# A change to a kernel

A Trainium2 kernel in Tile. Each change is traced through the code before it is run; then its result is given, and at the end why.

## The inputs

From the reference program:

~~~python
D_MODEL = 2048
BATCH = 1
SEQ = 512
DEPTH = 2
N_MIXERS = 2
N_FOX_LAYERS = (DEPTH + 1) // 2
N_RET_LAYERS = DEPTH // 2
FOX_HEAD_DIM = 128
FOX_HEADS = D_MODEL // FOX_HEAD_DIM
FOX_WIDTH = FOX_HEADS * FOX_HEAD_DIM
FOX_BLOCK = 128
FOX_IN_COLS = 4 * FOX_WIDTH + FOX_HEADS
RET_QK_DIM = 256
RET_HEADS = D_MODEL // RET_QK_DIM
RET_V_DIM = 2 * RET_QK_DIM
RET_QK_WIDTH = RET_HEADS * RET_QK_DIM
RET_V_WIDTH = RET_HEADS * RET_V_DIM
RET_CHUNK = 128
RET_IN_COLS = 2 * RET_QK_WIDTH + 2 * RET_V_WIDTH
ROPE_BASE = 10000.0
LN_EPS = 1e-5
GN_EPS = 1e-6
QK_EPS = 1e-6
DEEPNORM_ALPHA = (2.0 * DEPTH) ** 0.25
DEEPNORM_BETA = (8.0 * DEPTH) ** -0.25
kernel_name = "fox_retnet_interleaved_deepnorm"
_drawn_inputs = setup_inputs
def setup_inputs(seed: int = 0) -> dict:
    key = jax.random.key(seed)
    ks = jax.random.split(key, 10)
    std_in = D_MODEL ** -0.5
    fox_col_scale = jnp.ones((FOX_IN_COLS,), jnp.float32).at[2 * FOX_WIDTH:3 * FOX_WIDTH].set(DEEPNORM_BETA)
    ret_col_scale = jnp.ones((RET_IN_COLS,), jnp.float32).at[
        2 * RET_QK_WIDTH:2 * RET_QK_WIDTH + RET_V_WIDTH].set(DEEPNORM_BETA)
    x = jax.random.normal(ks[0], (BATCH, SEQ, D_MODEL), jnp.float32)
    fox_w_in = jax.random.normal(ks[1], (N_FOX_LAYERS, D_MODEL, FOX_IN_COLS), jnp.float32) * std_in * fox_col_scale
    fox_b_f = 3.0 + 0.5 * jax.random.normal(ks[2], (N_FOX_LAYERS, FOX_HEADS), jnp.float32)
    fox_q_gain = 1.0 + 0.02 * jax.random.normal(ks[3], (N_FOX_LAYERS, FOX_HEAD_DIM), jnp.float32)
    fox_k_gain = 1.0 + 0.02 * jax.random.normal(ks[4], (N_FOX_LAYERS, FOX_HEAD_DIM), jnp.float32)
    fox_w_out = (jax.random.normal(ks[5], (N_FOX_LAYERS, FOX_WIDTH, D_MODEL), jnp.float32)
                 * (FOX_WIDTH ** -0.5) * DEEPNORM_BETA)
    ret_w_in = jax.random.normal(ks[6], (N_RET_LAYERS, D_MODEL, RET_IN_COLS), jnp.float32) * std_in * ret_col_scale
    ret_w_out = (jax.random.normal(ks[7], (N_RET_LAYERS, RET_V_WIDTH, D_MODEL), jnp.float32)
                 * (RET_V_WIDTH ** -0.5) * DEEPNORM_BETA)
    ln_gain = 1.0 + 0.02 * jax.random.normal(ks[8], (DEPTH, D_MODEL), jnp.float32)
    ln_bias = 0.02 * jax.random.normal(ks[9], (DEPTH, D_MODEL), jnp.float32)
    return {"x": x, "fox_w_in": fox_w_in, "fox_b_f": fox_b_f, "fox_q_gain": fox_q_gain,
            "fox_k_gain": fox_k_gain, "fox_w_out": fox_w_out, "ret_w_in": ret_w_in,
            "ret_w_out": ret_w_out, "ln_gain": ln_gain, "ln_bias": ln_bias}
def setup_inputs(seed=0):
    import zlib
    import numpy as np
    out = dict(_drawn_inputs(seed))
    spreads = {}
    factors = {'fox_b_f': 55.256, 'fox_q_gain': 31.324, 'fox_k_gain': 87.062}
    for name, (base, spread) in spreads.items():
        noise = np.random.default_rng([zlib.crc32(name.encode()), seed]).standard_normal(out[name].shape)
        drawn = base * np.exp(spread * noise) if base else spread * noise
        out[name] = __import__('jax').numpy.asarray(drawn.astype(out[name].dtype))
    for name, factor in factors.items():
        out[name] = (out[name] * factor).astype(out[name].dtype)
    return out
~~~

## The kernel

This version passes the check below.

~~~python
from collections import deque
from contextlib import ExitStack
from functools import partial
import numpy as np
import concourse.bass as bass
import concourse.tile as tile
from concourse import mybir
from concourse.masks import make_identity, make_causal_mask
from concourse._compat import with_exitstack
F32 = mybir.dt.float32
F32R = mybir.dt.float32r
I32 = mybir.dt.int32
AF = mybir.ActivationFunctionType
ALU = mybir.AluOpType
AX = mybir.AxisListType
P = 128
D = 2048
S = 512
KT = D // P
ST = S // P
FH = 16
RH = 8
LN_EPS = 1e-5
GN_EPS = 1e-6
QK_EPS = 1e-6
ALPHA = 4.0 ** 0.25
FOX_SCALE = P ** -0.5
NEG = -1e30
@with_exitstack
def trunk(ctx: ExitStack, tc: tile.TileContext, xT, x, fw_in, fb_f, columns, fw_out, rw_in, rw_out,
          ln_g, ln_b, rot, decay, out):
    nc = tc.nc
    pool = ctx.enter_context(tc.tile_pool(name="sb", bufs=1))
    psum = ctx.enter_context(tc.tile_pool(name="ps", bufs=1, space=bass.MemoryType.PSUM))
    dram = ctx.enter_context(tc.tile_pool(name="dr", bufs=1, space=bass.MemoryType.DRAM))
    def f32(t):
        return t.bitcast(F32)
    def sb8(name, dt=F32, bufs=1, tag=None):
        return pool.tile([P, 4, 512], dt, name=name, tag=tag or name, bufs=bufs)
    def sb2(name, dt=F32, bufs=2, tag=None):
        return pool.tile([P, 512], dt, name=name, tag=tag or name, bufs=bufs)
    def acc():
        return psum.tile([P, 512], F32, name="acc", tag="acc", bufs=5)
    def mmp():
        return psum.tile([P, 512], F32, name="mmp", tag="mmp", bufs=3)
    def trp():
        return mmp().rearrange("p (a b) -> p a b", a=4)
    ident = pool.tile([P, P], F32, name="ident")
    make_identity(nc, ident)
    causal = pool.tile([P, P], F32, name="causal")
    make_causal_mask(nc, causal, NEG)
    cols = pool.tile([P, 2 + 2 * KT], F32, name="cols")
    gq, gk = cols[:, 0:1], cols[:, 1:2]
    bf = pool.tile([FH, 1], F32, name="bf")
    pending = deque()
    def tick():
        if pending:
            piece = pending.popleft()
            if piece is not None:
                piece()
    def finish_pending():
        while pending:
            tick()
    def rsqrt(dst, src, n, scale, eps):
        v = pool.tile([P, n], F32, name="rsq_v", tag=f"rsq_v{n}", bufs=2)
        t = pool.tile([P, n], F32, name="rsq_t", tag=f"rsq_t{n}", bufs=2)
        nc.vector.tensor_scalar(v, src, scale, eps, op0=ALU.mult, op1=ALU.add)
        nc.vector.tensor_scalar(t.bitcast(I32), v.bitcast(I32), 1, None, op0=ALU.logical_shift_right)
        nc.vector.tensor_scalar(dst.bitcast(I32), t.bitcast(I32), -1.0, float(0x5F3759DF),
                                op0=ALU.mult, op1=ALU.add)
        for _ in range(3):
            nc.vector.tensor_mul(t, dst, dst)
            nc.vector.tensor_mul(t, t, v)
            nc.vector.tensor_scalar(t, t, -0.5, 1.5, op0=ALU.mult, op1=ALU.add)
            nc.vector.tensor_mul(dst, dst, t)
    def split(src, h, l):
        nc.scalar.activation(h, src, AF.Copy)
        nc.vector.tensor_sub(l, src, f32(h))
    def weights(parts, h=None, l=None):
        raw = pool.tile([P, 512], F32, name="w_raw", tag="w_raw", bufs=4)
        n = 0
        for w in parts:
            m = w.shape[1]
            nc.sync.dma_start(raw[:, n:n + m], w)
            n += m
        if h is None:
            h = pool.tile([P, 512], F32R, name="w_h", tag="w_h", bufs=3)
            l = pool.tile([P, 512], F32R, name="w_l", tag="w_l", bufs=3)
        split(raw, h, l)
        return h, l
    def mm3(ps, a, b, start, stop):
        nc.tensor.matmul(ps, a[0], b[0], start=start, stop=False)
        nc.tensor.matmul(ps, a[0], b[1], start=False, stop=False)
        nc.tensor.matmul(ps, a[1], b[0], start=False, stop=stop)
    def activations():
        return [pool.tile([P, KT, S], F32R, name=f"act_{i}", tag=f"act_{i}") for i in "hl"]
    act = activations()
    def load_x(k):
        raw = sb2("x_raw", tag="nat", bufs=4)
        nc.sync.dma_start(raw, xT[k * P:(k + 1) * P, :])
        split(raw, act[0][:, k], act[1][:, k])
        if k == 3:
            nc.sync.dma_start(cols, columns)
            nc.sync.dma_start(bf, fb_f.rearrange("a h -> h a"))
    def project_rows(src, cols, before=None, blocks=range(ST)):
        ps = [acc() for _ in blocks]
        for k in range(KT):
            if before is not None:
                before(k)
            w = weights([src[k * P:(k + 1) * P, c] for c in cols])
            for p, s in zip(ps, blocks):
                mm3(p, [t[:, k, s * P:(s + 1) * P] for t in act], w, k == 0, k == KT - 1)
            tick()
        return ps
    def project_cols(src, cols):
        ps = [acc() for _ in range(4)]
        for k in range(KT):
            w = weights([src[k * P:(k + 1) * P, c] for c in cols])
            for e in range(4):
                mm3(ps[e], [t[:, e * P:(e + 1) * P] for t in w], [t[:, k] for t in act], k == 0, k == KT - 1)
            tick()
        return ps
    z = pool.tile([P, ST, D], F32, name="z")
    def add_to_z(s, c, ps, first=False):
        zs = z[:, s, c * 512:(c + 1) * 512]
        if first:
            nc.vector.scalar_tensor_tensor(zs, zs, ALPHA, ps, op0=ALU.mult, op1=ALU.add)
        else:
            nc.vector.tensor_add(zs, zs, ps)
    def project_out(y, src, rows, first=False):
        n = y[0].shape[1]
        for c in range(4):
            ps = [acc() for _ in range(ST)]
            for k in range(n):
                w = weights([src[rows + k * P:rows + (k + 1) * P, c * 512:(c + 1) * 512]])
                for s in range(ST):
                    mm3(ps[s], [t[:, k, s * P:(s + 1) * P] for t in y], w, k == 0, k == n - 1)
                tick()
            for s in range(ST):
                add_to_z(s, c, ps[s], first)
    def project_out_last(y, src, rows, hold, finish):
        n = y[0].shape[1]
        for k in range(n):
            for c in range(4):
                weights([src[rows + k * P:rows + (k + 1) * P, c * 512:(c + 1) * 512]],
                        hold[k][0][:, c], hold[k][1][:, c])
        for s in range(ST):
            st = pool.tile([P, 4, 6], F32, name="ln_st", tag="ln_st", bufs=2)
            for c in range(4):
                ps = acc()
                for k in range(n):
                    mm3(ps, [t[:, k, s * P:(s + 1) * P] for t in y], [t[:, c] for t in hold[k]],
                        k == 0, k == n - 1)
                add_to_z(s, c, ps)
                nc.vector.bn_stats(st[:, c], z[:, s, c * 512:(c + 1) * 512])
            mv = pool.tile([P, 2], F32, name="ln_mv", tag="ln_mv", bufs=2)
            nc.vector.bn_aggr(mv, st)
            r = pool.tile([P, 1], F32, name="ln_r", tag="ln_r", bufs=2)
            rsqrt(r, mv[:, 1:2], 1, 1.0, LN_EPS)
            for c in range(4):
                finish(s, c, z[:, s, c * 512:(c + 1) * 512], mv[:, 0:1], r)
    def forget():
        ps = mmp()
        wf = pool.tile([P, KT, FH], F32, name="wf", tag="w_raw", bufs=4)
        nc.sync.dma_start(wf, fw_in[:, 4 * D:].rearrange("(k p) h -> p k h", p=P))
        wfh = pool.tile([P, KT, FH], F32R, name="wfh", tag="w_h", bufs=3)
        wfl = pool.tile([P, KT, FH], F32R, name="wfl", tag="w_l", bufs=3)
        split(wf, wfh, wfl)
        for k in range(KT):
            mm3(ps[:FH], (wfh[:, k], wfl[:, k]), [t[:, k] for t in act], k == 0, k == KT - 1)
        nf = lambda n, tag: sb2("fg_" + n, bufs=2, tag=tag)[:FH]
        f, a, u, c = nf("f", "y"), nf("a", "y"), nf("u", "p"), nf("c", "p")
        nc.scalar.activation(f, ps[:FH], AF.Identity, bias=bf)
        nc.scalar.activation(a, f, AF.Abs)
        nc.scalar.activation(a, a, AF.Exp, scale=-1.0)
        nc.vector.tensor_scalar(u, a, 1.0, None, op0=ALU.add)
        nc.scalar.activation(c, u, AF.Ln)
        nc.vector.tensor_scalar(u, u, -1.0, None, op0=ALU.add)
        nc.vector.tensor_sub(a, a, u)
        nc.vector.tensor_add(c, c, a)
        nc.vector.tensor_scalar(f, f, 0.0, None, op0=ALU.min)
        nc.vector.tensor_sub(c, f, c)
        o = u
        n = 1
        while n < S:
            nc.vector.tensor_copy(o[:, :n], c[:, :n])
            nc.vector.tensor_add(o[:, n:], c[:, n:], c[:, :S - n])
            c, o = o, c
            n *= 2
        rows = dram.tile([FH, S], F32, name="c_rows")
        nc.sync.dma_start(rows, c)
        ctok = pool.tile([P, ST, FH], F32, name="c_tok")
        def turn():
            ct = trp()
            for s in range(ST):
                nc.tensor.transpose(ct[:, s, :FH], c[:, s * P:(s + 1) * P], ident[:FH, :FH])
            nc.vector.tensor_copy(ctok, ct[:, :, :FH])
        pending.append(turn)
        return rows, ctok
    def normed(ps, gain, dst):
        ss = pool.tile([P, ST, 4], F32, name="rms_ss", tag="rms_ss", bufs=2)
        raw = [sb2("nat", bufs=4) for _ in range(ST)]
        for s in range(ST):
            nc.scalar.activation(raw[s], ps[s], AF.Copy)
        for s in range(ST):
            sq = sb2("sq", tag="tmp", bufs=2)
            nc.scalar.activation(sq, raw[s], AF.Square)
            nc.vector.reduce_sum(ss[:, s], sq.rearrange("p (h d) -> p h d", h=4), axis=AX.X)
        r = pool.tile([P, ST, 4], F32, name="rms_r", tag="rms_r", bufs=2)
        rsqrt(r.rearrange("p a b -> p (a b)"), ss.rearrange("p a b -> p (a b)"), 4 * ST, 1.0 / P, QK_EPS)
        for s in range(ST):
            v = raw[s].rearrange("p (h d) -> p h d", h=4)
            nc.vector.tensor_mul(v, v, r[:, s, :, None].to_broadcast([P, 4, P]))
        def turn(s):
            t = trp()
            for h in range(4):
                nc.tensor.transpose(t[:, h], raw[s][:, h * P:(h + 1) * P], ident)
            nc.vector.tensor_scalar(dst[:, :, s * P:(s + 1) * P], t, gain, None, op0=ALU.mult)
        pending.extend([None] * 5 + [partial(turn, s) for s in range(ST)])
    def fox_scores(heads, qT, kT, rows, ctok):
        pT = [sb8("pT", bufs=2) for _ in heads]
        cb, p = {}, {}
        def rows_of(i, q):
            head = heads[i]
            if q == 0:
                cb[i] = sb2("cb")
                nc.sync.dma_start(cb[i], rows[head:head + 1, :].to_broadcast([P, S]))
            j = head % 4
            n = (q + 1) * P
            ps = mmp()
            nc.tensor.matmul(ps[:, :n], qT[:, j, q * P:(q + 1) * P], kT[:, j, :n], start=True, stop=True)
            t = sb2("t", tag="tmp", bufs=2)
            nc.scalar.activation(t[:, :n], ps[:, :n], AF.Identity, scale=FOX_SCALE,
                                 bias=ctok[:, q, head:head + 1])
            nc.vector.tensor_sub(t[:, :n], t[:, :n], cb[i][:, :n])
            nc.vector.tensor_add(t[:, n - P:n], t[:, n - P:n], causal)
            m = pool.tile([P, 4], F32, name="sm", tag="sm", bufs=4)
            nc.vector.reduce_max(m[:, 0:1], t[:, :n], axis=AX.X)
            nc.vector.tensor_scalar(m[:, 1:2], m[:, 0:1], -1.0, None, op0=ALU.mult)
            p[i, q] = sb2("p")
            nc.scalar.activation(p[i, q][:, :n], t[:, :n], AF.Exp, bias=m[:, 1:2], accum_out=m[:, 2:3])
            nc.vector.reciprocal(m[:, 3:4], m[:, 2:3])
            nc.vector.tensor_scalar(p[i, q][:, :n], p[i, q][:, :n], m[:, 3:4], 0.5, op0=ALU.mult, op1=ALU.mult)
        def turn(i, q):
            tp = trp()
            for k in range(q + 1):
                nc.tensor.transpose(tp[:, k], p[i, q][:, k * P:(k + 1) * P], ident)
            nc.scalar.activation(pT[i][:, :q + 1, q * P:(q + 1) * P], tp[:, :q + 1], AF.Copy)
        steps = [(i, q) for i in range(len(heads)) for q in range(ST)]
        def step(n):
            if n >= 2:
                turn(*steps[n - 2])
            if n < len(steps):
                rows_of(*steps[n])
        pending.extend(partial(step, n) for n in range(len(steps) + 2))
        return pT
    def twice_silu(dst, ps):
        th = sb2("th", tag="tmp", bufs=2)
        nc.scalar.activation(th, ps, AF.Tanh, scale=0.5)
        nc.vector.scalar_tensor_tensor(dst, th, 1.0, ps, op0=ALU.add, op1=ALU.mult)
    def halves(i):
        t = pool.tile([P, 2, 2, S], F32R, name=f"y{i}", tag=f"y{i}")
        return t[:, 0], t[:, 1]
    def fox_group(g, prev):
        sl = lambda i: [slice(i * D + g * 512, i * D + (g + 1) * 512)]
        ps = project_rows(fw_in, sl(1), load_x if g == 0 else None)
        finish_pending()
        kT = sb8("kT", tag="qk_a")
        normed(ps, gk, kT)
        if g == 0:
            fox_group.c = forget()
        ps = project_rows(fw_in, sl(0))
        finish_pending()
        qT = sb8("qT", tag="qk_b")
        normed(ps, gq, qT)
        if g == 0:
            nc.sync.dma_start(z, x.rearrange("(s p) d -> p s d", p=P))
        pT = fox_scores([4 * g, 4 * g + 1], qT, kT, *fox_group.c)
        v = sb8("v")
        for s, ps in enumerate(project_rows(fw_in, sl(2))):
            nc.scalar.activation(v[:, s], ps, AF.Copy)
        sg = sb8("sg")
        for j, ps in enumerate(project_cols(fw_in, sl(3))):
            twice_silu(sg[:, j], ps)
        finish_pending()
        def head_out(j, pT, y):
            ps = mmp()
            for k in range(ST):
                nc.tensor.matmul(ps[:, k * P:], v[:, k, j * P:(j + 1) * P], pT[:, k, k * P:],
                                 start=k == 0, stop=k == ST - 1)
            t = sb2("y")
            nc.vector.tensor_mul(t, ps, sg[:, j])
            split(t, y[0][:, j % 2], y[1][:, j % 2])
        y0, y1 = halves(0), halves(1)
        def second():
            pT = fox_scores([4 * g + 2, 4 * g + 3], qT, kT, *fox_group.c)
            pending.extend([partial(head_out, 2, pT[0], y1), partial(head_out, 3, pT[1], y1)])
        if prev is None:
            head_out(0, pT[0], y0)
            head_out(1, pT[1], y0)
            second()
        else:
            pending.extend([None, partial(head_out, 0, pT[0], y0), partial(head_out, 1, pT[1], y0), second])
            project_out(prev, fw_out, g * 512 - 256)
        project_out(y0, fw_out, g * 512, g == 0)
        return y1
    y = None
    for g in range(4):
        y = fox_group(g, y)
    finish_pending()
    act = activations()
    def to_columns(s, c, zs, mean, r):
        nc.vector.tensor_scalar(zs, zs, mean, r, op0=ALU.subtract, op1=ALU.mult)
        def turn():
            ps = trp()
            for i in range(4):
                nc.tensor.transpose(ps[:, i], zs[:, i * P:(i + 1) * P], ident)
            t = sb2("hT", tag="nat", bufs=4).rearrange("p (i s) -> p i s", i=4)
            for i in range(4):
                k = c * 4 + i
                nc.scalar.activation(t[:, i], ps[:, i], AF.Identity, scale=cols[:, 2 + k:3 + k],
                                     bias=cols[:, 2 + KT + k:3 + KT + k])
            sl = (slice(None), slice(c * 4, c * 4 + 4), slice(s * P, (s + 1) * P))
            nc.scalar.activation(act[0][sl], t, AF.Copy)
            nc.gpsimd.tensor_sub(act[1][sl], t, f32(act[0][sl]))
        if s < 2:
            turn()
        else:
            pending.append(turn)
    hold = [[sb8("hold", F32R, tag=t, bufs=2 if t == "pT" else 1) for t in p] for p in (("qk_a", "qk_b"), ("pT", "pT"))]
    project_out_last(y, fw_out, 14 * P, hold, to_columns)
    cos = sb2("cos", tag="p")
    nc.sync.dma_start(cos, rot[0])
    sin = sb2("sin", tag="p")
    nc.sync.dma_start(sin, rot[1])
    def rotate(dst, t1, t2):
        a, b, c, d = (sb2("rope", bufs=4, tag="nat") for _ in range(4))
        nc.vector.tensor_mul(a, t1, cos)
        nc.vector.tensor_mul(b, t2, sin)
        nc.vector.tensor_mul(c, t1, sin)
        nc.vector.tensor_mul(d, t2, cos)
        nc.vector.tensor_sub(dst[:, 0], a, b)
        nc.vector.tensor_add(dst[:, 1], c, d)
    def finish_residual():
        for c in range(4):
            cs = slice(c * 512, (c + 1) * 512)
            g, b = sb2("ln_g", tag="y"), sb2("ln_b", tag="y")
            nc.sync.dma_start(g, ln_g[0:1, cs].to_broadcast([P, 512]))
            nc.sync.dma_start(b, ln_b[0:1, cs].to_broadcast([P, 512]))
            for s in range(ST):
                zs = z[:, s, cs]
                nc.vector.tensor_mul(zs, zs, g)
                nc.vector.tensor_add(zs, zs, b)
    def ret_head(h, prev):
        last = h == RH - 1
        v = sb8("v_h", F32R, tag="v"), sb8("v_l", F32R, tag="pT", bufs=2)
        inner = sb8("inner_h", F32R, tag="pT", bufs=2), sb8("inner_l", F32R, tag="sg")
        o = sb8("o", tag="qk_a")
        mv = pool.tile([P, ST, 2], F32, name="gn_mv", tag="gn_mv", bufs=2)
        def values(blocks=range(ST)):
            c0 = 2 * D + h * 512
            ps = project_rows(rw_in, [slice(c0, c0 + 512)], blocks=blocks)
            for s, p in zip(blocks, ps):
                split(p, v[0][:, s], v[1][:, s])
        def queries_keys():
            ps = project_cols(rw_in, [slice(D + h * 256, D + (h + 1) * 256), slice(h * 256, (h + 1) * 256)])
            finish_pending()
            raw = sb8("qk_raw", tag="qk_b")
            for i in range(4):
                nc.scalar.activation(raw[:, i], ps[i], AF.Copy)
            qk = sb8("qk", tag="qk_a")
            rotate(qk[:, 0:2], raw[:, 0], raw[:, 1])
            rotate(qk[:, 2:4], raw[:, 2], raw[:, 3])
            dec = sb2("dec", tag="cb")
            nc.sync.dma_start(dec, decay[h])
            def scores(k):
                n = S - k * P
                ps = mmp()
                for i in range(2):
                    nc.tensor.matmul(ps[:, :n], qk[:, i, k * P:(k + 1) * P], qk[:, 2 + i, k * P:],
                                     start=i == 0, stop=i == 1)
                t = sb2("in", tag="y")
                nc.vector.tensor_mul(t[:, :n], ps[:, :n], dec[:, :n])
                split(t[:, :n], inner[0][:, k, k * P:], inner[1][:, k, k * P:])
            pending.extend([None] * 4 + [partial(scores, k) for k in range(ST)])
        def mix(q):
            ps = mmp()
            for k in range(q + 1):
                mm3(ps, [t[:, k, q * P:(q + 1) * P] for t in inner], [t[:, k] for t in v], k == 0, k == q)
            nc.scalar.activation(o[:, q], ps, AF.Copy)
            st = pool.tile([P, 6], F32, name="gn_st", tag="gn_st", bufs=2)
            nc.vector.bn_stats(st, o[:, q])
            nc.vector.bn_aggr(mv[:, q], st)
        def norm():
            r = pool.tile([P, ST], F32, name="gn_r", tag="gn_r", bufs=2)
            var = pool.tile([P, ST], F32, name="gn_var", tag="gn_var", bufs=2)
            nc.vector.tensor_copy(var, mv[:, :, 1])
            rsqrt(r, var, ST, 1.0, GN_EPS)
            nc.vector.tensor_scalar(r, r, 0.5, None, op0=ALU.mult)
            for q in range(ST):
                nc.vector.tensor_scalar(o[:, q], o[:, q], mv[:, q, 0:1], r[:, q:q + 1],
                                        op0=ALU.subtract, op1=ALU.mult)
        if h == 0:
            values((0, 1))
            values((2, 3))
            queries_keys()
            finish_residual()
        else:
            queries_keys()
            values()
        pending.extend([partial(mix, q) for q in range(ST)] + [norm])
        if prev is not None and not last:
            project_out(prev, rw_out, (h - 1) * 512, h == 1)
        c0 = 4 * D + h * 512
        gate = project_rows(rw_in, [slice(c0, c0 + 512)])
        finish_pending()
        y = [sb8("ry", F32R, tag="pT", bufs=2) if last else sb8("ry", F32R, tag=f"y{i}") for i in range(2)]
        for q in range(ST):
            sg = sb2("rsg", tag="nat", bufs=4)
            twice_silu(sg, gate[q])
            nc.vector.tensor_mul(o[:, q], o[:, q], sg)
        def turn(q):
            t = trp()
            for i in range(4):
                nc.tensor.transpose(t[:, i], o[:, q, i * P:(i + 1) * P], ident)
            sl = (slice(None), slice(None), slice(q * P, (q + 1) * P))
            split(t, y[0][sl], y[1][sl])
        pending.extend([None, None] + [partial(turn, q) for q in range(ST)])
        if last:
            project_out(prev, rw_out, (h - 1) * 512)
        return y
    y = None
    for h in range(RH):
        y = ret_head(h, y)
    finish_pending()
    wh, wl = activations()
    g = sb8("ln_gain", tag="sg").rearrange("p a b -> p (a b)")
    b = sb8("ln_bias", tag="v").rearrange("p a b -> p (a b)")
    nc.sync.dma_start(g, ln_g[1:2, :].to_broadcast([P, D]))
    nc.sync.dma_start(b, ln_b[1:2, :].to_broadcast([P, D]))
    def store(s, c, zs, mean, r):
        cs = slice(c * 512, (c + 1) * 512)
        nc.vector.scalar_tensor_tensor(zs, zs, mean, g[:, cs], op0=ALU.subtract, op1=ALU.mult)
        nc.vector.scalar_tensor_tensor(zs, zs, r, b[:, cs], op0=ALU.mult, op1=ALU.add)
        nc.sync.dma_start(out[s * P:(s + 1) * P, cs], zs)
    hold = [(wh[:, 4 * k:4 * k + 4], wl[:, 4 * k:4 * k + 4]) for k in range(4)]
    project_out_last(y, rw_out, (RH - 1) * 512, hold, store)
def tables():
    freq = (10000.0 ** (-np.arange(0, 256, 2) / 256.0)).astype(np.float32)
    ang = freq[:, None] * np.arange(S, dtype=np.float32)[None, :]
    rot = np.stack([np.cos(ang.astype(np.float64)), np.sin(ang.astype(np.float64))]).astype(np.float32)
    lg = np.log1p(-np.exp2(-5.0 - np.arange(RH)))
    diff = np.arange(S)[None, :] - np.arange(P)[:, None]
    dec = np.where(diff >= 0, np.exp(np.maximum(diff, 0)[None] * lg[:, None, None]), 0.0) * 256 ** -0.5
    return rot, dec.astype(np.float32)
def kernel(x, fox_w_in, fox_b_f, fox_q_gain, fox_k_gain, fox_w_out, ret_w_in, ret_w_out, ln_gain, ln_bias):
    import concourse.bacc as bacc
    from concourse.bass_utils import run_bass_kernel_spmd
    rot, dec = tables()
    columns = [np.asarray(a).reshape(-1, P).T for a in (fox_q_gain, fox_k_gain, ln_gain[0], ln_bias[0])]
    columns = np.concatenate(columns, axis=1)
    arrays = {
        "xT": np.ascontiguousarray(np.asarray(x)[0].T), "x": np.asarray(x)[0],
        "fw_in": np.asarray(fox_w_in)[0], "fb_f": fox_b_f, "columns": columns,
        "fw_out": np.asarray(fox_w_out)[0], "rw_in": np.asarray(ret_w_in)[0], "rw_out": np.asarray(ret_w_out)[0],
        "ln_g": ln_gain, "ln_b": ln_bias, "rot": rot, "decay": dec,
    }
    arrays = {k: np.ascontiguousarray(v) for k, v in arrays.items()}
    nc = bacc.Bacc("TRN2", target_bir_lowering=False, num_devices=1)
    args = [nc.dram_tensor(f"in_{k}", v.shape, F32, kind="ExternalInput").ap() for k, v in arrays.items()]
    out = nc.dram_tensor("out", (S, D), F32, kind="ExternalOutput").ap()
    with tile.TileContext(nc) as tc:
        trunk(tc, *args, out)
    r = run_bass_kernel_spmd(nc, [{f"in_{k}": v for k, v in arrays.items()}], core_ids=[0])
    return r.results[0]["out"].reshape(1, S, D)
~~~

## The check

Each version is built for the chip and then run in the instruction-level simulator with its race detector on. The run must end, and the outputs must be finite and agree with the reference within bounds. A version can fail by a data race, a semaphore race, a deadlock, NaN or inf, wrong values, a read of memory that it has not written, or a refusal by the build. The simulator fills memory that was never written with NaN and refuses most reads of bytes that still belong to an earlier tile. Tile gives a tile its slot at its first write; tiles of one tag take their slots in the order in which the code first writes them, while other ready work may be reordered; a deadlock over slots is found when the kernel is built.

## Change 1, to the kernel above

~~~diff
--- before.py
+++ after.py
@@ -62,17 +62,19 @@
         while pending:
             tick()
     def rsqrt(dst, src, n, scale, eps):
-        v = pool.tile([P, n], F32, name="rsq_v", tag=f"rsq_v{n}", bufs=2)
+        h = pool.tile([P, n], F32, name="rsq_h", tag=f"rsq_h{n}", bufs=2)
         t = pool.tile([P, n], F32, name="rsq_t", tag=f"rsq_t{n}", bufs=2)
-        nc.vector.tensor_scalar(v, src, scale, eps, op0=ALU.mult, op1=ALU.add)
-        nc.vector.tensor_scalar(t.bitcast(I32), v.bitcast(I32), 1, None, op0=ALU.logical_shift_right)
-        nc.vector.tensor_scalar(dst.bitcast(I32), t.bitcast(I32), -1.0, float(0x5F3759DF),
+        nc.vector.tensor_scalar(h, src, 0.5 * scale, 0.5 * eps, op0=ALU.mult, op1=ALU.add)
+        nc.vector.tensor_scalar(t.bitcast(I32), h.bitcast(I32), 1, None, op0=ALU.logical_shift_right)
+        nc.vector.tensor_scalar(dst.bitcast(I32), t.bitcast(I32), -1.0, float(0x5EF759DF - 2 ** 31),
                                 op0=ALU.mult, op1=ALU.add)
         for _ in range(3):
-            nc.vector.tensor_mul(t, dst, dst)
-            nc.vector.tensor_mul(t, t, v)
-            nc.vector.tensor_scalar(t, t, -0.5, 1.5, op0=ALU.mult, op1=ALU.add)
-            nc.vector.tensor_mul(dst, dst, t)
+            if n == 1:
+                nc.vector.scalar_tensor_tensor(t, dst, dst, h, op0=ALU.mult, op1=ALU.mult)
+            else:
+                nc.vector.tensor_mul(t, dst, dst)
+                nc.vector.tensor_mul(t, t, h)
+            nc.vector.scalar_tensor_tensor(dst, t, 1.5, dst, op0=ALU.subtract, op1=ALU.mult)
     def split(src, h, l):
         nc.scalar.activation(h, src, AF.Copy)
         nc.vector.tensor_sub(l, src, f32(h))
@@ -102,12 +104,12 @@
         if k == 3:
             nc.sync.dma_start(cols, columns)
             nc.sync.dma_start(bf, fb_f.rearrange("a h -> h a"))
-    def project_rows(src, cols, before=None, blocks=range(ST)):
+    def project_rows(src, cols, before=None, blocks=range(ST), ready=()):
         ps = [acc() for _ in blocks]
         for k in range(KT):
             if before is not None:
                 before(k)
-            w = weights([src[k * P:(k + 1) * P, c] for c in cols])
+            w = ready[k] if k < len(ready) else weights([src[k * P:(k + 1) * P, c] for c in cols])
             for p, s in zip(ps, blocks):
                 mm3(p, [t[:, k, s * P:(s + 1) * P] for t in act], w, k == 0, k == KT - 1)
             tick()
@@ -127,24 +129,24 @@
             nc.vector.scalar_tensor_tensor(zs, zs, ALPHA, ps, op0=ALU.mult, op1=ALU.add)
         else:
             nc.vector.tensor_add(zs, zs, ps)
-    def project_out(y, src, rows, first=False):
+    def project_out(y, src, rows, first=False, blocks=range(ST)):
         n = y[0].shape[1]
         for c in range(4):
-            ps = [acc() for _ in range(ST)]
+            ps = [acc() for _ in blocks]
             for k in range(n):
                 w = weights([src[rows + k * P:rows + (k + 1) * P, c * 512:(c + 1) * 512]])
-                for s in range(ST):
-                    mm3(ps[s], [t[:, k, s * P:(s + 1) * P] for t in y], w, k == 0, k == n - 1)
+                for p, s in zip(ps, blocks):
+                    mm3(p, [t[:, k, s * P:(s + 1) * P] for t in y], w, k == 0, k == n - 1)
                 tick()
-            for s in range(ST):
-                add_to_z(s, c, ps[s], first)
-    def project_out_last(y, src, rows, hold, finish):
+            for p, s in zip(ps, blocks):
+                add_to_z(s, c, p, first)
+    def hold_weights(src, rows, hold):
+        for k, parts in enumerate(hold):
+            for c in range(4):
+                weights([src[rows + k * P:rows + (k + 1) * P, c * 512:(c + 1) * 512]], *(t[:, c] for t in parts))
+    def project_out_last(y, hold, finish, blocks=range(ST)):
         n = y[0].shape[1]
-        for k in range(n):
-            for c in range(4):
-                weights([src[rows + k * P:rows + (k + 1) * P, c * 512:(c + 1) * 512]],
-                        hold[k][0][:, c], hold[k][1][:, c])
-        for s in range(ST):
+        for s in blocks:
             st = pool.tile([P, 4, 6], F32, name="ln_st", tag="ln_st", bufs=2)
             for c in range(4):
                 ps = acc()
@@ -153,12 +155,9 @@
                         k == 0, k == n - 1)
                 add_to_z(s, c, ps)
                 nc.vector.bn_stats(st[:, c], z[:, s, c * 512:(c + 1) * 512])
-            mv = pool.tile([P, 2], F32, name="ln_mv", tag="ln_mv", bufs=2)
+            mv = pool.tile([P, 2], F32, name="ln_mv", tag="ln_mv", bufs=4)
             nc.vector.bn_aggr(mv, st)
-            r = pool.tile([P, 1], F32, name="ln_r", tag="ln_r", bufs=2)
-            rsqrt(r, mv[:, 1:2], 1, 1.0, LN_EPS)
-            for c in range(4):
-                finish(s, c, z[:, s, c * 512:(c + 1) * 512], mv[:, 0:1], r)
+            finish(s, mv)
     def forget():
         ps = mmp()
         wf = pool.tile([P, KT, FH], F32, name="wf", tag="w_raw", bufs=4)
@@ -279,56 +278,72 @@
         v = sb8("v")
         for s, ps in enumerate(project_rows(fw_in, sl(2))):
             nc.scalar.activation(v[:, s], ps, AF.Copy)
+        o = []
+        def mix(j, pT):
+            ps = mmp()
+            for k in range(ST):
+                nc.tensor.matmul(ps[:, k * P:], v[:, k, j * P:(j + 1) * P], pT[:, k, k * P:],
+                                 start=k == 0, stop=k == ST - 1)
+            return ps
+        def mixed(j):
+            o.append(sb2("o", tag="y"))
+            nc.scalar.activation(o[j], mix(j, pT[j]), AF.Copy)
+        pending.extend([partial(mixed, 0), partial(mixed, 1),
+                        lambda: pT.extend(fox_scores([4 * g + 2, 4 * g + 3], qT, kT, *fox_group.c))])
         sg = sb8("sg")
         for j, ps in enumerate(project_cols(fw_in, sl(3))):
             twice_silu(sg[:, j], ps)
         finish_pending()
-        def head_out(j, pT, y):
-            ps = mmp()
-            for k in range(ST):
-                nc.tensor.matmul(ps[:, k * P:], v[:, k, j * P:(j + 1) * P], pT[:, k, k * P:],
-                                 start=k == 0, stop=k == ST - 1)
+        def gated(j, o, y):
             t = sb2("y")
-            nc.vector.tensor_mul(t, ps, sg[:, j])
+            nc.vector.tensor_mul(t, o, sg[:, j])
             split(t, y[0][:, j % 2], y[1][:, j % 2])
         y0, y1 = halves(0), halves(1)
-        def second():
-            pT = fox_scores([4 * g + 2, 4 * g + 3], qT, kT, *fox_group.c)
-            pending.extend([partial(head_out, 2, pT[0], y1), partial(head_out, 3, pT[1], y1)])
-        if prev is None:
-            head_out(0, pT[0], y0)
-            head_out(1, pT[1], y0)
-            second()
-        else:
-            pending.extend([None, partial(head_out, 0, pT[0], y0), partial(head_out, 1, pT[1], y0), second])
+        for j in range(2):
+            gated(j, o[j], y0)
+        pending.extend(partial(lambda j: gated(j, mix(j, pT[j]), y1), j) for j in (2, 3))
+        if prev is not None:
             project_out(prev, fw_out, g * 512 - 256)
-        project_out(y0, fw_out, g * 512, g == 0)
-        return y1
+        if g < 3:
+            project_out(y0, fw_out, g * 512, g == 0)
+            return y1
+        finish_pending()
+        return y0, y1
     y = None
     for g in range(4):
         y = fox_group(g, y)
-    finish_pending()
+    y0, y1 = y
     act = activations()
-    def to_columns(s, c, zs, mean, r):
-        nc.vector.tensor_scalar(zs, zs, mean, r, op0=ALU.subtract, op1=ALU.mult)
-        def turn():
+    def to_columns(s, mv):
+        def turn(c):
+            zs = z[:, s, c * 512:(c + 1) * 512]
             ps = trp()
             for i in range(4):
                 nc.tensor.transpose(ps[:, i], zs[:, i * P:(i + 1) * P], ident)
             t = sb2("hT", tag="nat", bufs=4).rearrange("p (i s) -> p i s", i=4)
             for i in range(4):
                 k = c * 4 + i
-                nc.scalar.activation(t[:, i], ps[:, i], AF.Identity, scale=cols[:, 2 + k:3 + k],
-                                     bias=cols[:, 2 + KT + k:3 + KT + k])
+                g, b = cols[:, 2 + k:3 + k], cols[:, 2 + KT + k:3 + KT + k]
+                nc.scalar.activation(t[:, i], ps[:, i], AF.Identity, scale=g, bias=b)
             sl = (slice(None), slice(c * 4, c * 4 + 4), slice(s * P, (s + 1) * P))
             nc.scalar.activation(act[0][sl], t, AF.Copy)
             nc.gpsimd.tensor_sub(act[1][sl], t, f32(act[0][sl]))
-        if s < 2:
-            turn()
-        else:
-            pending.append(turn)
+        r = pool.tile([P, 1], F32, name="ln_r", tag="ln_r", bufs=2)
+        rsqrt(r, mv[:, 1:2], 1, 1.0, LN_EPS)
+        for c in range(4):
+            zs = z[:, s, c * 512:(c + 1) * 512]
+            nc.vector.tensor_scalar(zs, zs, mv[:, 0:1], r, op0=ALU.subtract, op1=ALU.mult)
+        pending.extend([None] * (2 - s % 2) + [partial(turn, c) for c in range(4)])
+    def value_columns(h):
+        return [slice(2 * D + h * 512, 2 * D + (h + 1) * 512)]
     hold = [[sb8("hold", F32R, tag=t, bufs=2 if t == "pT" else 1) for t in p] for p in (("qk_a", "qk_b"), ("pT", "pT"))]
-    project_out_last(y, fw_out, 14 * P, hold, to_columns)
+    hold_weights(fw_out, 14 * P, hold)
+    project_out(y0, fw_out, 12 * P, blocks=(0, 1))
+    project_out_last(y1, hold, to_columns, (0, 1))
+    project_out(y0, fw_out, 12 * P, blocks=(2, 3))
+    finish_pending()
+    ready = [weights([rw_in[k * P:(k + 1) * P, c] for c in value_columns(0)]) for k in range(3)]
+    project_out_last(y1, hold, to_columns, (2, 3))
     cos = sb2("cos", tag="p")
     nc.sync.dma_start(cos, rot[0])
     sin = sb2("sin", tag="p")
@@ -342,24 +357,25 @@
         nc.vector.tensor_sub(dst[:, 0], a, b)
         nc.vector.tensor_add(dst[:, 1], c, d)
     def finish_residual():
-        for c in range(4):
+        gb = {}
+        def part(c, s):
             cs = slice(c * 512, (c + 1) * 512)
-            g, b = sb2("ln_g", tag="y"), sb2("ln_b", tag="y")
-            nc.sync.dma_start(g, ln_g[0:1, cs].to_broadcast([P, 512]))
-            nc.sync.dma_start(b, ln_b[0:1, cs].to_broadcast([P, 512]))
-            for s in range(ST):
-                zs = z[:, s, cs]
-                nc.vector.tensor_mul(zs, zs, g)
-                nc.vector.tensor_add(zs, zs, b)
+            if s == 0:
+                gb[c] = sb2("ln_g", tag="y"), sb2("ln_b", tag="y")
+                for t, src in zip(gb[c], (ln_g, ln_b)):
+                    nc.sync.dma_start(t, src[0:1, cs].to_broadcast([P, 512]))
+            zs = z[:, s, cs]
+            nc.vector.tensor_mul(zs, zs, gb[c][0])
+            nc.vector.tensor_add(zs, zs, gb[c][1])
+        pending.extend(partial(part, c, s) for c in range(4) for s in range(ST))
     def ret_head(h, prev):
         last = h == RH - 1
         v = sb8("v_h", F32R, tag="v"), sb8("v_l", F32R, tag="pT", bufs=2)
         inner = sb8("inner_h", F32R, tag="pT", bufs=2), sb8("inner_l", F32R, tag="sg")
         o = sb8("o", tag="qk_a")
         mv = pool.tile([P, ST, 2], F32, name="gn_mv", tag="gn_mv", bufs=2)
-        def values(blocks=range(ST)):
-            c0 = 2 * D + h * 512
-            ps = project_rows(rw_in, [slice(c0, c0 + 512)], blocks=blocks)
+        def values(blocks=range(ST), ready=()):
+            ps = project_rows(rw_in, value_columns(h), blocks=blocks, ready=ready)
             for s, p in zip(blocks, ps):
                 split(p, v[0][:, s], v[1][:, s])
         def queries_keys():
@@ -368,21 +384,30 @@
             raw = sb8("qk_raw", tag="qk_b")
             for i in range(4):
                 nc.scalar.activation(raw[:, i], ps[i], AF.Copy)
-            qk = sb8("qk", tag="qk_a")
-            rotate(qk[:, 0:2], raw[:, 0], raw[:, 1])
-            rotate(qk[:, 2:4], raw[:, 2], raw[:, 3])
+            qk_l = sb8("qk_l", F32R, tag="qk_a")
+            qk = f32(qk_l)
+            qk_h = []
+            def turn(i):
+                rotate(qk[:, i:i + 2], raw[:, i], raw[:, i + 1])
+            def parts(i):
+                if i == 0:
+                    qk_h.append(sb8("qk_h", F32R, tag="qk_b"))
+                for j in (i, i + 1):
+                    split(qk[:, j], qk_h[0][:, j], qk_l[:, j])
             dec = sb2("dec", tag="cb")
             nc.sync.dma_start(dec, decay[h])
             def scores(k):
                 n = S - k * P
+                m = max(n, 256)
                 ps = mmp()
                 for i in range(2):
-                    nc.tensor.matmul(ps[:, :n], qk[:, i, k * P:(k + 1) * P], qk[:, 2 + i, k * P:],
-                                     start=i == 0, stop=i == 1)
+                    mm3(ps[:, :m], [t[:, i, k * P:(k + 1) * P] for t in (qk_h[0], qk_l)],
+                        [t[:, 2 + i, S - m:] for t in (qk_h[0], qk_l)], i == 0, i == 1)
                 t = sb2("in", tag="y")
-                nc.vector.tensor_mul(t[:, :n], ps[:, :n], dec[:, :n])
+                nc.vector.tensor_mul(t[:, :n], ps[:, m - n:m], dec[:, :n])
                 split(t[:, :n], inner[0][:, k, k * P:], inner[1][:, k, k * P:])
-            pending.extend([None] * 4 + [partial(scores, k) for k in range(ST)])
+            pending.extend([partial(turn, 0), None, partial(turn, 2), None, partial(parts, 0), partial(parts, 2), None, None]
+                           + [partial(scores, k) for k in range(ST)])
         def mix(q):
             ps = mmp()
             for k in range(q + 1):
@@ -401,10 +426,11 @@
                 nc.vector.tensor_scalar(o[:, q], o[:, q], mv[:, q, 0:1], r[:, q:q + 1],
                                         op0=ALU.subtract, op1=ALU.mult)
         if h == 0:
-            values((0, 1))
+            values((0, 1), ready)
+            finish_pending()
             values((2, 3))
+            finish_residual()
             queries_keys()
-            finish_residual()
         else:
             queries_keys()
             values()
@@ -438,13 +464,22 @@
     b = sb8("ln_bias", tag="v").rearrange("p a b -> p (a b)")
     nc.sync.dma_start(g, ln_g[1:2, :].to_broadcast([P, D]))
     nc.sync.dma_start(b, ln_b[1:2, :].to_broadcast([P, D]))
-    def store(s, c, zs, mean, r):
-        cs = slice(c * 512, (c + 1) * 512)
-        nc.vector.scalar_tensor_tensor(zs, zs, mean, g[:, cs], op0=ALU.subtract, op1=ALU.mult)
-        nc.vector.scalar_tensor_tensor(zs, zs, r, b[:, cs], op0=ALU.mult, op1=ALU.add)
-        nc.sync.dma_start(out[s * P:(s + 1) * P, cs], zs)
+    def store(s, mv):
+        r = pool.tile([P, 1], F32, name="ln_r", tag="ln_r", bufs=2)
+        rsqrt(r, mv[:, 1:2], 1, 1.0, LN_EPS)
+        for c in range(4):
+            cs = slice(c * 512, (c + 1) * 512)
+            zs = z[:, s, cs]
+            nc.vector.scalar_tensor_tensor(zs, zs, mv[:, 0:1], g[:, cs], op0=ALU.subtract, op1=ALU.mult)
+            if s < ST - 1:
+                nc.scalar.activation(zs, zs, AF.Copy, scale=r)
+                nc.gpsimd.tensor_add(zs, zs, b[:, cs])
+            else:
+                nc.vector.scalar_tensor_tensor(zs, zs, r, b[:, cs], op0=ALU.mult, op1=ALU.add)
+            nc.sync.dma_start(out[s * P:(s + 1) * P, cs], zs)
     hold = [(wh[:, 4 * k:4 * k + 4], wl[:, 4 * k:4 * k + 4]) for k in range(4)]
-    project_out_last(y, rw_out, (RH - 1) * 512, hold, store)
+    hold_weights(rw_out, (RH - 1) * 512, hold)
+    project_out_last(y, hold, store)
 def tables():
     freq = (10000.0 ** (-np.arange(0, 256, 2) / 256.0)).astype(np.float32)
     ang = freq[:, None] * np.arange(S, dtype=np.float32)[None, :]
~~~

### Trace

1. The hunks in order.
 - `rsqrt`: tag `rsq_h{n}` replaces `rsq_v{n}`, there is a new magic constant, and `scalar_tensor_tensor` steps do the refinement.
 - `project_rows` takes `ready`, and `project_out` takes `blocks`.
 - The weight loads move to `hold_weights`. `project_out_last` takes `blocks` and calls `finish(s, mv)`. `ln_mv` gets 4 buffers.
 - `fox_group`: mixes 0 and 1 move into the gate projection. Their results go to `sb2("o", tag="y")`, and `gated` reads them later. The second pair of scores starts earlier. The last group returns both halves.
 - `to_columns`, the final fox projection in two halves of rows, and the three `ready` weights on tags `w_h`/`w_l`.
 - `finish_residual` becomes pending pieces on tag `y`.
 - `queries_keys`: `qk_l` on `qk_a`, `qk_h` on `qk_b`, and scores through `mm3`.
 - `store`: part of the work goes to ScalarE and GpSimd.

2. `rsqrt`, constant. Does the seed still hold? With h = v/2 the bits fall by 0x00800000, and after the shift by 0x00400000. 0x5F3759DF - 0x00400000 = 0x5EF759DF. Subtracting 2**31 sets the sign bit. For v = 1, h is 0x3F000000 and t is 0x1F800000. The result is -0x2108A621 - 0x1F800000 = -0x4088A621, which is bits 0xBF7759DF, about -0.966. The largest t, 0x3FC00000, gives -0x60C8A621, inside int32.

3. `rsqrt`, sign. Each trip computes y <- (y*y*h - 1.5)*y, which is the Newton step times -1. The signs go negative, positive, negative, positive over three trips. The final value is positive. For n == 1 the scalar `dst` is [P, 1], a legal pointer scalar that shares its start partition with the other inputs.

4. Space. The large tags come to: act 65536, z 32768, qk_a and qk_b 16384, pT 16384, v and sg 16384, y0 and y1 16384, the w tags 20480, nat 8192, and tmp, y, p and cb 16384. That is 208896. The small tiles (ident 512, causal 512, cols 160, bf 32, rsq 512, ln 384, c_tok, rms and sm 640, gn 256) come to 3008. The total is 211904 against about 212,800. The growth in `ln_mv` of 64 bytes is already counted. It fits.

5. `fox_group`, g = 0, queue of pieces. After `normed(ps, gq, qT)` the queue holds 5 Nones and 4 turns. `fox_scores` adds 8 + 2 steps, so 19 in all. The value projection ticks 16 times and 3 remain. Then `mixed(0)`, `mixed(1)` and the lambda are appended. `project_cols` ticks 16 times: 3, then 2 mixes, then the lambda, which appends 10 steps, all taken by the last tick. So pT tiles 2 and 3 are written after mixes 0 and 1 have read tiles 0 and 1, and the two `pT` slots serve in order. `v` is filled by the ScalarE copies before `mixed(0)` is emitted. No read precedes its write here.

6. The same stretch, PSUM. `project_cols` holds four `acc` slots of 5. The pieces take one `mmp` tile at a time of 3, each evacuated by its own ScalarE or VectorE instruction, so these tags turn over.

7. Tag `y`, which slots are held? `o.append(sb2("o", tag="y"))` runs twice. `sb2` has `bufs=2` by default, and the tag string is "y". The first write of o[0] is `nc.scalar.activation(o[j], mix(j, pT[j]), AF.Copy)`. The earlier users of the tag at g = 0 are `f` and `a` of `forget`. Their readers are all emitted in `forget` itself, so both slots come free. o[0] takes one and o[1] the other.

8. What releases them? Their only reader is `gated(j, o[j], y0)`, after `finish_pending()`. It does `t = sb2("y")`, where `tag or name` gives "y", the same tag with the same two slots. The first write of t is `nc.vector.tensor_mul(t, o, sg[:, j])`. That instruction needs a free `y` slot before it can be placed. o[0] cannot be released before its last accessor, which is this same multiply. Could o[1] be released instead? Its last accessor is the multiply of `gated(1, ...)`, which writes another tile of tag "y" whose first write comes after that of t. So both slots are held by tiles whose remaining readers each need a new slot.

9. Does some other tag separate them? `halves` names its tiles `y0` and `y1`, which are distinct strings and do not help; the `split` in `gated` writes those. Nothing between `mixed` and `gated` reads o for the last time, and reordering other ready work cannot supply a slot. The parent had `nc.vector.tensor_mul(t, ps, sg[:, j])` with ps in PSUM, so only t used tag "y". With o in the tag, three tiles must be live at the first multiply against two buffers. The cycle closes in group 0.

10. Remaining places.
 - Heads 2 and 3 in `gated(j, mix(j, pT[j]), y1)` read PSUM and do not enlarge the cycle.
 - `ready` holds three `w_h`/`w_l` tiles. The `project_out_last(y1, hold, to_columns, (2, 3))` that follows uses held weights only, so no fourth tile is wanted before they are read.
 - `qk_h` on `qk_b` follows `raw`, whose last readers are the two `turn` pieces ahead of `parts(0)`. `o` on `qk_a` is first written in `mix`, after `scores`.
 - `scores(3)`: n = 128, m = 256. The columns read are 256 to 511, and `ps[:, m - n:m]` picks the last 128, which match k = 3.
 - `store`: ScalarE scales by the [P, 1] `r`, and GpSimd adds two SBUF operands, so PSUM is not touched.

11. Weighing. The arithmetic of `rsqrt`, the space and the later tags close. The `y` tag does not: o[0] and o[1] fill both slots, and the first `gated` multiply needs a third tile while it reads o[0]. This holds on every schedule and arises while slots are assigned, before any simulation. The forecast is a deadlock over slots, reported when the kernel is built.

Verdict before the run: it deadlocks (chance of passing: 3 in 100).

### Result

The version deadlocked.

~~~text
DeadlockException: Deadlock detected!
Tile cb_3371 (needed by I-3372, InstDMACopy from kernel.py::226) is waiting for a slot of tag 'cb' (without tag= or offset=, a tile's tag is its name) of pool 'sb' (bufs=2); all of that tag's slots are held by cb_2968, cb_3106.
Tile y_1865 (needed by I-1866, InstTensorTensor from kernel.py::299) is waiting for a slot of tag 'y' (without tag= or offset=, a tile's tag is its name) of pool 'sb' (bufs=2); all of that tag's slots are held by o_1475, o_1500.
Tile w_h_1959 (needed by I-1961, InstActivation from kernel.py::79) is waiting for a slot of tag 'w_h' (without tag= or offset=, a tile's tag is its name) of pool 'sb' (bufs=3); all of that tag's slots are held by w_h_1879, w_h_1906, w_h_1941.
Tile w_raw_2045 (needed by I-2046, InstDMACopy from kernel.py::86) is waiting for a slot of tag 'w_raw' (without tag= or offset=, a tile's tag is its name) of pool 'sb' (bufs=4); all of that tag's slots are held by w_raw_1957, w_raw_1983, w_raw_2001, w_raw_2027.
If the tiles on a line above must be live at the same time, raise bufs= for their tag or give some of them another tag.
  line 507, in kernel: with tile.TileContext(nc) as tc:
~~~

## Trying a fix

Steps 7 to 9 found this fault. The message's line on y_1865 (I-1866, kernel.py::299) is the first multiply of `gated`; o_1475 and o_1500 hold both slots of tag 'y'. The product can take a slot outside that tag; a third buffer there exceeds the space total of step 4.

~~~diff
--- before.py
+++ after.py
@@ -296,5 +296,5 @@
         finish_pending()
         def gated(j, o, y):
-            t = sb2("y")
+            t = sb2("y", tag="tmp")
             nc.vector.tensor_mul(t, o, sg[:, j])
             split(t, y[0][:, j % 2], y[1][:, j % 2])
~~~

The product takes a `tmp` slot. The earlier `sq`, `t` and `th` tiles there are read at once, so it never waits on `o`, and each `gated` frees one `y` slot. Space stays at 211904. From group 1 on, the products of heads 2 and 3 may hold both `tmp` slots until `prev` leaves tag `y1`; `project_out(prev, ...)` needs neither tag. The remaining risk is a later fault hidden so far, such as the ScalarE step in `store`. Chance of passing: 84 in 100.

The patched version was refused by the build.

~~~text
DOES NOT COMPILE: [INTERNAL_ERROR] [NCC_INLA001] Unhandled exception with message: === BIR verification failed ===
Reason: Instruction output is consumed by FP32r matmult I-9538 but is not rounded to FP32r
Instruction: I-9371
Opcode: TensorTensor
Instruction Source: (TensorTensor: I-9371)Source Kernel "kernel:"File "kernel.py",line 357
Output index: 0
Argument AP:
Access Pattern: [[2048,128],[1,512]]
Offset: 0
Memory Location: {qk_l_9338}@SB<0,144704>(128x8192)#Internal DebugInfo: <qk_l_9338||[128, 4, 512]>
[cut]
~~~

### A second try, on top of the first

The first fault is gone: no slot deadlock is reported, and the build now refuses a second fault that it hid. The shown part of the message, which is cut, says that I-9371 at kernel.py line 357 writes memory of qk_l_9338 without rounding to FP32r, while FP32r matmult I-9538 consumes it. `qk = f32(qk_l)` is a plain view of the `F32R` tile, and `rotate` writes through it with a `tensor_sub`; `scores` then feeds `qk_l` to `mm3`. The later `split` overwrites the bytes but does not excuse the first writer. Change 1 set this off with `qk = f32(qk_l)`. A repair can keep the full-precision rotation in an F32 tile and give the low part its own F32R tile without new space. The other printed F32R tiles receive only `split` or equivalent F32R outputs.

~~~diff
--- before.py
+++ after.py
@@ -385,6 +385,6 @@
             for i in range(4):
                 nc.scalar.activation(raw[:, i], ps[i], AF.Copy)
-            qk_l = sb8("qk_l", F32R, tag="qk_a")
-            qk = f32(qk_l)
+            qk_l = sb8("qk_l", F32R, tag="y0" if h == 0 else "v")
+            qk = sb8("qk", tag="qk_a")
             qk_h = []
             def turn(i):
~~~

Every write to `qk_l` is then the F32R output of `split`. No tag grows. At head 0 tag `y0` is idle until the later `turn` pieces; `v` already holds values. At later heads the twelve pieces fit in the sixteen ticks of `values()`, so `qk_l` is written and read on `v` before `v_h` is first written. `qk` leaves `qk_a` before `o`. What remains is a further hidden build or value fault, perhaps in `store`. Chance of passing: 83 in 100.

The patched version passed the check.

The run confirms both patches together: the build accepts the version, the slots turn over and the values agree; it was not run on a chip. Neither patch was tested alone to a pass. They cure both faults, since the product leaves tag `y` and `qk_l` has its own F32R tile. One sentence of the first try is too wide: only the `gated` calls of heads 0 and 1 free a `y` slot, since those of heads 2 and 3 read PSUM. On heads 1 to 7 they give up an overlap: `v_h` shares tag `v` with `qk_l`, so its first write waits for the last `scores`.

## Why change 1 failed

For the first fault the deciding rule comes from the code and the message: a tile keeps its slot until its last accessor, and a tag has `bufs` slots. In the passing kernel `nc.vector.tensor_mul(t, ps, sg[:, j])` read PSUM, so only `t` used the tag.

For the second, the rule is in the build's message: an output that an FP32r matmul consumes must be rounded to FP32r. Before the change, `qk` was an F32 tile read by plain F32 matmuls, so `rotate` could write it unrounded. In change 1 `split` rewrote all of `qk_l` before `scores` read it, so no wrong operand value is shown: the second patch meets the build's rule on writers and leaves the arithmetic as it was.

On a chip. The build stops while the instructions are being ordered, so no program exists and nothing reaches a chip.

The trace in hindsight. The forecast was right, by the true cause; steps 7 to 9 decided it. The recount gives 208896 + 3008 = 211904 bytes, 19 pieces before the value projection with 3 left after it, and, in exact integers, the seed 0xBF7759DF for v = 1. Step 2 leaves out a rounding there: by the Trainium skill's page on VectorE, integer operands are computed in fp32, exact only below 2^24, so the low bits of the seed can differ. The steps that follow refine the seed, and the values agreed.

The trace named no second fault. Step 10 followed the slots of `qk_h` and `o` but not the dtype of what `rotate` writes through `qk = f32(qk_l)`, and the build refused that once the deadlock was gone. The patched version passed with the lines of steps 2, 3 and 5 unchanged, which agrees with their closings on values and order; it changes two of the tags on which the new tiles sit.

To carry over. When a change parks results in tiles of an existing tag, count the parked tiles plus the output tile of the instruction that consumes them, comparing tag strings with defaults such as `tag or name`, against `bufs`. When it moves a matmul to F32R operands, check also that every arithmetic instruction that writes those tiles, through a bitcast view too, gives an F32R output.
